# A change to a kernel

A Trainium2 kernel in raw Bass. Each change is traced through the code before it is run; then its result is given, and at the end why.

## The inputs

From the reference program:

~~~python
D_MODEL = 1024
BATCH = 1
SEQ = 512
DEPTH = 2
GRID_W = 64
CTX_LEN = 256
N_MIXERS = 2
N_SSD_LAYERS = (DEPTH + N_MIXERS - 1) // N_MIXERS
N_ATTN_LAYERS = DEPTH // N_MIXERS
EPS = 1e-6
SSD_EXPAND = 2
D_INNER = SSD_EXPAND * D_MODEL
SSD_HEADDIM = 64
SSD_HEADS = D_INNER // SSD_HEADDIM
SSD_GROUPS = 8
SSD_HPG = SSD_HEADS // SSD_GROUPS
D_STATE = 128
CONV_W = 5
SSD_CHUNK = 128
CONV_DIM = D_INNER + 2 * SSD_GROUPS * D_STATE
SSD_IN_DIM = 2 * D_INNER + 2 * SSD_GROUPS * D_STATE + 2 * SSD_HEADS
HEAD_DIM = 64
N_Q_HEADS = D_MODEL // HEAD_DIM
N_KV_HEADS = 4
Q_PER_KV = N_Q_HEADS // N_KV_HEADS
D_ATTN = N_Q_HEADS * HEAD_DIM
QKV_DIM = (N_Q_HEADS + 2 * N_KV_HEADS) * HEAD_DIM
ROPE_AXIS_DIM = HEAD_DIM // 2
ROPE_THETA = 10000.0
Q_BLOCK = 128
N_EXPERTS = 16
D_EXPERT = D_MODEL
EC_CAPACITY = 2
DEPTH_2 = 1
CHUNK = 64
N_MEM = 256
BRANCH_WIDTH = 512
N_BRANCH = 3
LRU_WIDTH = BRANCH_WIDTH
LRU_BLOCKS = 8
LRU_BLOCK = LRU_WIDTH // LRU_BLOCKS
CONV_WIDTH = 4
LRU_C = 8.0
def setup_inputs(seed=0):
    out = dict(first_inputs(seed))
    for name, value in second_inputs(seed + 1).items():
        if name != "x":
            out[name + "_2"] = value
    return out
def setup_inputs(seed=0):
    import zlib
    import numpy as np
    out = dict(_drawn_inputs(seed))
    spreads = {}
    factors = {'attn_q_norm_w': 8.0,
     'attn_k_norm_w': 8.0,
     'lru_b_a_2': 22.642,
     'lru_b_x_2': 8.0,
     'pool_scale_2': 4.909,
     'b_gate_2': 8.0,
     'g_mix_post_2': 3.454,
     'g_mem_pre_2': 4.44,
     'g_mem_kv_2': 2.959,
     'g_mem_post_2': 13.894,
     'g_ffn_pre_2': 11.422,
     'g_ffn_post_2': 22.021}
    for name, (base, spread) in spreads.items():
        noise = np.random.default_rng([zlib.crc32(name.encode()), seed]).standard_normal(out[name].shape)
        drawn = base * np.exp(spread * noise) if base else spread * noise
        out[name] = __import__('jax').numpy.asarray(drawn.astype(out[name].dtype))
    for name, factor in factors.items():
        out[name] = (out[name] * factor).astype(out[name].dtype)
    return out
~~~

## The kernel

This version passes the check below. Parts that the changes do not touch are left out, as marked.

~~~python
# ... lines 1 to 3 stand in the diff
from concourse import mybir
F32 = mybir.dt.float32
F32R = mybir.dt.float32r
BF16 = mybir.dt.bfloat16
ALU = mybir.AluOpType
ACT = mybir.ActivationFunctionType
AX = mybir.AxisListType
P = 128
D = 1024
KD = D // P
LAT, CTX = 512, 256
NL, NC = LAT // P, CTX // P
NT = NL + NC
# ... lines 17 to 19 left out
DI = 2048
H = 32
HD = 64
G = 8
HPG = H // G
NS = 128
# ... lines 26 to 29 left out
E = 16
# ... lines 31 to 39 left out
CUT = 2 * HALF
BLOCKS = SLOT // CUT
CUTS = 4
# ... lines 43 to 49 left out
class Ring:
# ... lines 51 to 59 left out
        self.hi, self.lo = env.hi, env.lo
# ... lines 61 to 66 left out
    def take(self, marks):
        first, before = len(self.ends), self.marks
        for m in marks:
            self.marks += m
            self.ends.append([(self.done, self.marks)])
        return first, before
    def take_cut(self, chunks):
        before, blocks_before, out = self.marks, self.blocks_p, []
        self.done_ahead, self.ahead = self.ahead, 0
        for blocks in chunks:
            if isinstance(blocks, int):
                self.marks += blocks
                self.ends.append([(self.done, self.marks)])
                continue
            for ks, cols, marks in blocks:
                self.marks += marks
                self.blocks_p += 1
                out.append((len(self.ends), ks, cols, self.marks))
            self.ends.append([(self.low_p, self.blocks_p)])
        return out, before, blocks_before
    def cut_high(self, eng, blocks, views, m):
        k, ks, cols, _ = blocks[m]
        if m == 0 or blocks[m - 1][0] != k:
            self.wait(eng, k)
        if m >= CUTS:
            eng.wait_ge(self.done, blocks[m - CUTS][3])
        src, hi = views[k][:, ks, cols], self.part(self.hi, m, ks, cols)
        if eng is self.act:
            return eng.activation(hi, src, ACT.Copy)
        return eng.tensor_copy(hi, src)
    def cut_low(self, pool, blocks, views, m):
        k, ks, cols, _ = blocks[m]
        hi, lo = self.part(self.hi, m, ks, cols), self.part(self.lo, m, ks, cols)
# ... lines 100 to 138 left out
class Feed:
# ... lines 140 to 143 left out
    def load(self, sp, layer, e, c):
# ... lines 145 to 150 left out
        dst = self.slots[c].rearrange("p (k n) -> p k n", k=src.shape[1])
        sp.dma_start(dst, src).then_inc(self.landed[c], 16)
    def wait(self, eng, layer, e, c):
        eng.wait_ge(self.landed[c], 16 * (layer * E + e + 1))
    def block(self, c, b):
        return self.slots[c][:, b * CUT:(b + 1) * CUT]
class Stage:
    def __init__(self, env, base):
        self.env = env
        self.at = base
    def __enter__(self):
        self.es = ExitStack()
# ... lines 163 to 167 left out
    def sb(self, name, shape):
        size = int(np.prod(shape[1:]))
        self.at += size
        assert self.at <= AREA, (name, self.at)
        return carve(self.env, self.at - size, shape)
    def sbr(self, name, shape, dtype=F32R):
        self.at = -(-self.at // 8) * 8
        self.at += int(np.prod(shape[1:]))
        return carve_r(self.env, f"{name}_{self.env.stage}", self.at - int(np.prod(shape[1:])), shape, dtype)
    def sem(self, name):
        num = self.bank[self.n]
        self.n += 1
        return self.es.enter_context(self.env.nc.semaphore(f"{name}_{self.env.stage}", num))
# ... lines 181 to 198 left out
def carve_r(env, name, at, shape, dtype=F32R):
# ... lines 200 to 215 left out
def setup(env):
    nc, ins = env.nc, env.ins
    with Stage(env, 0) as st:
# ... lines 219 to 235 left out
        ps = env.ps
# ... lines 237 to 268 left out
        def _(pe):
            pe.wait_ge(masks, 2)
            pe.wait_ge(loaded, 16 * (len(pieces) + 1))
            for t in range(tiles):
                pe.transpose(ps[:, t, 0:P], rows[:, t, :], env.ident[:]).then_inc(turned, 1)
# ... lines 274 to 289 left out
def col(env, name, i=0):
    a = env.col_at[name] + i
    return env.cols[:, a:a + 1]
class Modulate:
    def __init__(self, env, st, chunks, banks, keep=()):
        self.env, self.chunks, self.banks, self.keep = env, chunks, banks, keep
# ... lines 296 to 322 left out
    def products(self, pe, i, k):
        env, bank = self.env, self.banks[0]
# ... lines 325 to 330 left out
        for q in range(KD):
            j = 32 * (q % 4)
            mm = pe.matmul(env.ps[j:j + 32, bank, :], self.cond[:, q, :], w[:, q, :], start=q < 4, stop=q >= 4,
                           skip_group_check=True)
        mm.then_inc(env.mod_used, 1)
    def copy(self, act, i):
# ... lines 337 to 339 left out
        act.activation(self.part, self.env.ps[:, self.banks[0], :], ACT.Copy).then_inc(self.copied, 1)
# ... lines 341 to 357 left out
    def file(self, dve, i):
        env, (layer, c) = self.env, self.chunks[i]
        q = {0: 0, 1: 1, 3: 2, 4: 3}.get(c // 2)
        dve.wait_ge(self.turned, i + 1)
        if q is not None:
            v = env.ps[:, self.banks[1], 0:8].rearrange("p (k v) -> p v k", v=2)
            dst = env.modc[:, q, :, 4 * (c % 2):4 * (c % 2) + 4]
# ... lines 365 to 377 left out
def prologue(env, base, hT):
    ps, ring = env.ps, env.ring_
    x, (hh, hl) = env.x0, hT
    mc = lambda q, u, k: env.modc[:, q, u, k:k + 1]
    groups = [(o, m, u, k) for a in (0, 4) for o, m, u in ((0, LAT, 0), (LAT, CTX, 1)) for k in range(a, a + 4)]
    with Stage(env, base) as st:
# ... lines 384 to 397 left out
        def _(pool):
            mod.prepare(pool)
            for n, (o, m, u, k) in enumerate(groups):
                pool.wait_ge(out, n + 1)
                pool.tensor_copy(hh[:, k, o:o + m], whole[:, n % 4, 0:m]).then_inc(high, 1)
# ... lines 403 to 455 left out
        def _(dve):
# ... lines 457 to 463 left out
            for n, (o, m, u, k) in enumerate(groups):
# ... lines 465 to 471 left out
                dve.tensor_tensor(hl[:, k, o:o + m], whole[:, n % 4, 0:m], hh[:, k, o:o + m], ALU.subtract).then_inc(low, 1)
# ... lines 473 to 476 left out
        mm = pe.matmul(out, a, b, start=start and n == 0, stop=stop and n == 2)
    return mm
def norm_turn(env, base, src, hT, groups, width=D, token_out=None, load=None, keep=None, ssd=False, ahead=()):
    parts = isinstance(hT, tuple)
    ps, ring = env.ps, env.ring_
    nt = sum(g[1] for g in groups)
    kd = width // P
    with Stage(env, base) as st:
        if ssd:
            xb, zb, dsk = st.sb("x_tiles", [P, 2, width]), st.sb("z_tiles", [P, 2, width]), st.sb("d_skip", [P, H])
# ... lines 487 to 500 left out
        d_in, dx, gated = st.sem("d_in"), st.sem("d_times_x"), st.sem("gated")
# ... lines 502 to 505 left out
        def _(sp):
# ... lines 507 to 509 left out
            if ssd:
                sp.dma_start(dsk, env.ins["ssd_D"].rearrange("a h -> (a h)").partition_broadcast(P)).then_inc(d_in, 16)
# ... lines 512 to 523 left out
        def _(pool):
            if ssd:
                pool.wait_ge(d_in, 16)
                for i in range(nt):
                    pool.wait_ge(xt_in[i % 2], 16 * (i // 2 + 1))
                    v = xb[:, i % 2, :].rearrange("p (h e) -> p h e", e=HD)
                    pool.tensor_tensor(v, v, dsk.unsqueeze(2).broadcast_to([P, H, HD]), ALU.mult).then_inc(dx, 1)
# ... lines 531 to 533 left out
        def _(act):
            for i in range(nt + 2):
# ... lines 536 to 546 left out
                if ssd and i >= 2:
                    act.wait_ge(inverse, i - 1)
                    act.activation(xn[:, i - 2, :], src[:, t0 + i - 2, :], ACT.Copy, scale=rstd[:, i - 2:i - 1]).then_inc(scaled, 1)
            n = 0
            for gi, (_, m, sc, sh) in enumerate(groups):
                for k in range(kd):
                    if parts and not sh:
                        act.wait_ge(turned, n + 1)
                        o = groups[gi][0] * P
                        act.activation(hT[0][:, k, o:o + m * P], ps[:, n % 8, 0:m * P], ACT.Copy, scale=sc(k)).then_inc(high, 1)
                    elif parts:
# ... lines 558 to 560 left out
                        act.activation(whole[:, n % 2, 0:m * P], ps[:, n % 8, 0:m * P], ACT.Identity,
                                       scale=sc(k), bias=sh(k) if sh else 0.0).then_inc(out[n % 2], 1)
                    elif k % 2 == 1:
                        act.wait_ge(turned, n + 1)
                        o = groups[gi][0] * P
                        act.activation(hT[:, k, o:o + m * P], ps[:, n % 8, 0:m * P], ACT.Identity,
                                       scale=sc(k), bias=sh(k) if sh else 0.0).then_inc(out[1], 1)
                    n += 1
        @block.vector
        def _(dve):
            for i in range(nt + 2):
                if ssd and i < nt:
                    y = src[:, t0 + i, :]
                    dve.wait_ge(dx, i + 1)
# ... lines 575 to 642 left out
def ssd_project(env, t, base):
    ps, ring, ins = env.ps, env.ring_, env.ins
    nz, nx = DI // HALF, (DI + 2 * G * NS) // HALF
    ft = nx * 4
    with Stage(env, base) as st:
# ... lines 648 to 668 left out
        parts = [[(all_k, slice(0, 2 * H), 2)]] + [marked(HALF)] * nz + [[(all_k, slice(f * P, (f + 1) * P), 2) for f in range(4)]] * nx
# ... lines 670 to 682 left out
        def _(sp):
# ... lines 684 to 691 left out
            for f in range(ft):
                if f % 4 == 0:
                    load(sp, nz + 1 + f // 4)
                if f >= 16:
                    sp.wait_ge(silu, f + 1)
                    dst = env.bt_dram if f < 24 else env.ct_dram
                    sp.dma_start(dst[:, f % 8, :], sx[:, f % 2, :]).then_inc(fm_out[f % 2], 16)
                if 1 <= f <= 24:
                    q_ = f - 1
                    sp.wait_ge(filed, f)
                    dst, a = (env.x_dram, q_ * P) if q_ < 16 else (env.b_dram, (q_ - 16) * P)
# ... lines 703 to 788 left out
        def _(act):
            for j, (o, w_) in enumerate(two_w):
                act.wait_ge(ring.done, m0 + closed[j])
                act.activation(sx[0:2 * H, 0, o:o + w_], ps[0:2 * H, 5 - j, 0:w_], ACT.Copy).then_inc(out, 1)
            act.wait_ge(alog_in, 16)
            act.activation(alog[:], alog[:], ACT.Exp).then_inc(a_exp, 1)
            act.wait_ge(dt_turned, 1)
            act.activation(raw[:], ps[:, 5, 0:NT * 2 * H], ACT.Copy).then_inc(dt_raw, 1)
            act.wait_ge(dt_neg, 1)
            act.activation(e[:], e[:], ACT.Exp).then_inc(dt_exp, 1)
# ... lines 799 to 807 left out
            for f in range(ft):
                if f >= 2:
                    act.wait_ge(conv, f - 1)
                for j, (o, m, at) in enumerate(((0, LAT, PADL), (LAT, CTX, LATP + PADL))):
                    g = g0 + 2 * f + j
                    act.wait_ge(ring.done, m0 + closed[g])
                    act.activation(pad[:, f % 2, at:at + m], ps[:, (g - g0) % 4, 0:m], ACT.Copy).then_inc(out, 1)
# ... lines 815 to 819 left out
                dst = sx[:, f % 2, :]
                act.activation(dst[:, 0:LAT], cv[:, f % 2, 0:LAT], ACT.Silu)
                act.activation(dst[:, LAT:TOK], cv[:, f % 2, LATP:LATP + CTX], ACT.Silu)
# ... lines 823 to 826 left out
        def _(dve):
# ... lines 828 to 830 left out
            dve.tensor_tensor(r3, r3, env.dtb[:].unsqueeze(1).broadcast_to([P, NT, 2 * H]), ALU.add)
# ... lines 832 to 841 left out
            dve.tensor_tensor(t.a[:], t.dt[:], alog[:].unsqueeze(1).broadcast_to([P, NT, 2 * H]), ALU.mult)
# ... lines 843 to 854 left out
            for f in range(ft):
# ... lines 856 to 866 left out
                for j in range(1, TAPS):
                    dve.drain()
                    last = dve.scalar_tensor_tensor(c, pad[:, f % 2, j:j + width], col(env, "ssd_conv_w", j * 32 + f), c,
                                                    ALU.mult, ALU.add)
                last.then_inc(conv, 1)
                if 1 <= f <= 24:
                    file(f - 1)
            mod.file(dve, mod.n - 1)
def ssd_scan(env, t, base):
# ... lines 876 to 881 stand in the diff
        ct = st.sb("c_features", [P, 2, G * P])
        bk = st.sb("b_tokens", [P, 2, G * NS])
        xde = st.sb("x_dt_decayed", [P, 2, DI])
        nacum = st.sb("log_dt_minus_acum", [P, NT, 2 * H])
        lndt = st.sb("log_dt", [P, NT, 2 * H])
        ea = st.sb("exp_acum", [P, NT, 2 * H])
# ... lines 888 to 917 stand in the diff
                sp.dma_start(v(bt, m), env.bt_dram[:, :, tok]).then_inc(in_s[m % 2], 16)
                sp.dma_start(v(ct, m), env.ct_dram[:, :, tok]).then_inc(in_s[m % 2], 16)
                sp.dma_start(bk[:, m % 2, :], env.b_dram[c, :, :]).then_inc(in_s[m % 2], 16)
                if m == 1:
                    env.ring_.load_to(sp, len(env.ring_.ends) + SLOTS)
        @block.tensor
        def _(pe):
            af = flat(t.a[:])
            for b, lhs in enumerate((env.tri[:, 0, :], env.tri[:, 1, :], env.tri[:, 2, :], env.tri[:, 3, :], env.ones[:])):
                mm = pe.matmul(ps[:, b, 0:NT * 2 * H], lhs, af, start=True, stop=True)
            mm.then_inc(sums, 1)
            for c in range(NT):
                for d in range(2):
# ... lines 931 to 981 stand in the diff
            act.wait_ge(sums, 1)
            f = lambda x, d: x[:, :, d * H:(d + 1) * H]
            v = lambda b, d: ps[:, b, 0:NT * 2 * H].rearrange("p (t h) -> p t h", t=NT)[:, :, d * H:(d + 1) * H]
            for d in range(2):
                act.activation(f(ea, d), v(d, d), ACT.Exp)
                act.activation(f(de, d), v(2 + d, d), ACT.Exp)
                act.activation(f(dec, d), v(4, d), ACT.Exp)
            act.drain().then_inc(sums_e, 1)
            act.wait_ge(acT_s, 1)
# ... lines 991 to 1008 stand in the diff
            hv = lambda x: x.rearrange("p (h e) -> p h e", e=HD)
            def scale_x(m, g0, g1):
                d, i, c = steps[m]
                if g0 == 0:
                    pool.wait_ge(in_s[m % 2], 64 * (m // 2 + 1))
                w = slice(g0 * W, g1 * W)
                n_h = (g1 - g0) * HPG
                sp_ = lambda x: x[:, c, d * H + g0 * HPG:d * H + g1 * HPG].unsqueeze(2).broadcast_to([P, n_h, HD])
                last = pool.tensor_tensor(hv(xde[:, m % 2, w]), hv(xs[:, m % 2, w]), sp_(de), ALU.mult)
                if g1 == G:
                    last.then_inc(xd_s, 1)
# ... lines 1020 to 1044 stand in the diff
                hs = slice(d * H, (d + 1) * H)
                dve.scalar_tensor_tensor(nacum[:, :, hs], v, -1.0, lndt[:, :, hs], ALU.mult, ALU.add)
            dve.tensor_tensor(de, de, t.dt[:], ALU.mult)
            dve.drain().then_inc(sums_v, 1)
# ... lines 1049 to 1087 stand in the diff
    with Stage(env, base) as st:
        spread = st.sb("row_weights", [P, D])
        o = st.sb("product", [P, NL, D])
        junk = st.sb("squares", [P, HALF])
        ss = st.sb("mean_squares", [P, 3, NL])
        row_in, x_in, squared, eps_in = st.sem("row_in"), st.sem("x_in"), st.sem("squared"), st.sem("eps_in")
        rooted, summed, stored = st.sem("rooted"), st.sem("rows_summed"), st.sem("rows_stored")
# ... lines 1095 to 1129 left out
        def _(act):
            def square(n, j):
                act.wait_ge(ring.done, closed(n, j))
                act.drain()
                act.activation(junk, ps[:, 4 * n + j, :], ACT.Square, scale=float(D) ** -0.5,
# ... lines 1135 to 1187 left out
def gate_turn(env, base, y, rstd, parts):
    ps, ring = env.ps, env.ring_
    order = list(reversed(range(NT)))
    with Stage(env, base) as st:
# ... lines 1192 to 1223 left out
        def _(act):
            for p, i in enumerate(order):
# ... lines 1226 to 1229 left out
                for b in range(4):
                    act.wait_ge(turned, 4 * p + b + 1)
                    act.activation(quad(parts[i][0], b), bank(p, b), ACT.Copy).then_inc(high, 1)
# ... lines 1233 to 1245 left out
def ssd_out(env, base, X, rstd, parts, gates, load):
    ps, ring = env.ps, env.ring_
    kd, pairs = 2 * KD, KD
    per = pairs - 1 + NT
    with Stage(env, base) as st:
# ... lines 1251 to 1282 left out
        def _(act):
            for m, (k, ks, cols, _) in enumerate(cuts):
                if m == 0 or cuts[m - 1][0] != k:
                    ring.wait(act, k)
                if m >= CUTS:
                    act.wait_ge(ring.done, cuts[m - CUTS][3])
# ... lines 1289 to 1318 left out
def dispatch(env, layer, X, nt):
    ps = env.ps
# ... lines 1321 to 1324 left out
    with Stage(env, X_END) as st:
# ... lines 1326 to 1390 left out
        def _(pe):
# ... lines 1392 to 1425 left out
            pe.transpose(ps[0:PICK[0], 1, 64:64 + rows], val, env.ident[0:rows, 0:rows]).then_inc(by_slot, 1)
        @block.scalar
        def _(act):
            for i in range(nt):
                act.wait_ge(turned, 2 * i + 1)
                act.activation(xT[:, 0:4, i * P:(i + 1) * P], ps[:, 2 * (i % 3), :].rearrange("p (k t) -> p k t", k=4),
                               ACT.Copy).then_inc(out_a, 1)
                act.drain()
                act.activation(junk, X[:, i, :], ACT.Square, scale=float(D) ** -0.5, accum_out=ss[:, i:i + 1]).then_inc(squared, 1)
# ... lines 1435 to 1437 left out
            act.activation(lg, lg, ACT.Exp).then_inc(exped, 1)
        @block.vector
        def _(dve):
# ... lines 1441 to 1486 left out
            for u, (o, m) in enumerate(segs):
                last = dve.tensor_tensor(aff[:, 0:m, 32 * u:32 * u + E], lg[:, o:o + m, :],
# ... lines 1489 to 1512 left out
def experts(env, layer, X, nt):
    ps, ring, feed = env.ps, env.ring_, env.feed
    segs = [(0, PICK[0], 0)] + ([(PICK[0], PICK[1], 1)] if nt > NL else [])
    S = sum(s[1] for s in segs)
# ... lines 1517 to 1519 left out
    with Stage(env, 0) as st:
# ... lines 1521 to 1534 left out
        y_s, g2_in, back = st.sem("rows_ready"), st.sem("row_gates_in"), st.sem("rows_back")
        block = st.block()
        part = lambda x, more, m: x[:, m % DEEP, :] if m % DEEP < CUTS else more[:, m % DEEP - CUTS, :]
        hi, lo = (lambda m: part(env.hi, hi2, m)), (lambda m: part(env.lo, lo2, m))
# ... lines 1539 to 1734 left out
def project(env, base, jobs, mix=None):
    ps, ring = env.ps, env.ring_
    with Stage(env, base) as st:
# ... lines 1738 to 1742 left out
        if mix is not None:
# ... lines 1744 to 1746 left out
            zeroed, w_in, neg, ex = st.sem("blocks_zeroed"), st.sem("blocks_in"), st.sem("negated"), st.sem("exponent")
        block = st.block()
        @block.sync
        def _(sp):
            ring.load_to(sp, len(ring.ends) + SLOTS)
            if mix is not None:
                sp.wait_ge(zeroed, 1)
                for m, name in enumerate(("lru_w_a_2", "lru_w_x_2")):
                    for b in range(2):
                        src = env.ins[name][0].rearrange("(c b) i j -> b i c j", b=2)[b]
                        dst = mix.wg[b * 64:(b + 1) * 64, m, :].rearrange("p (c j) -> p c j", c=4)[:, :, b * 64:(b + 1) * 64]
# ... lines 1758 to 1852 left out
def copy_to(dst, func=ACT.Copy):
    return lambda act, s: act.activation(dst, s, func)
def attend_masked_pairs(env, base, q, k, v, mask, oT, scale):
    ps = env.ps
# ... lines 1857 to 1918 left out
            def exponentials(n):
                act.wait_ge(shift, n + 1)
                if n >= 2:
                    act.wait_ge(turned, 2 * (n - 1))
                for r in range(2):
                    act.activation(prob[:, n % 2, r, 0:keys(n)], both(n)[:, r, :], ACT.Exp, scale=scale,
                                   bias=stat[:, n % 4, 1, r:r + 1], accum_out=stat[:, n % 4, 2, r:r + 1]).then_inc(exped, 1)
# ... lines 1926 to 1960 left out
    ps = env.ps
# ... lines 1962 to 2073 left out
def attend_pairs(env, base, pairs, keys, scale):
    ps = env.ps
    kt = keys // P
    n_units = NL * len(pairs)
    with Stage(env, base) as st:
# ... lines 2079 to 2102 left out
        def _(pe):
# ... lines 2104 to 2126 left out
            def output(n):
# ... lines 2128 to 2134 left out
                for t in range(kt):
                    for r in range(2):
                        b = r * keys + t * P
                        pe.matmul(ps[rows[r], 6 + m % 2, a:a + P], vs[t], pT[:, n % 2, b:b + P], start=t == 0, stop=t == kt - 1,
                                  skip_group_check=True)
# ... lines 2140 to 2154 left out
        def _(act):
            def exponentials(n):
                act.wait_ge(shift, n + 1)
                if n >= 2:
                    act.wait_ge(turned, 3 * (n - 1))
                for r in range(2):
                    act.activation(prob[:, n % 2, head(r)], spot(n, r * keys, (r + 1) * keys), ACT.Exp, scale=scale,
                                   bias=one(n, r, 1), accum_out=one(n, r, 2)).then_inc(exped, 1)
# ... lines 2163 to 2221 left out
def project_qkv(env, base, q, kv, h, qT, kT):
    ps, ins, ring = env.ps, env.ins, env.ring_
# ... lines 2224 to 2226 left out
    with Stage(env, base) as st:
# ... lines 2228 to 2254 left out
        def evacuate(eng, n):
            dst = kT[:, turns[n][1], :] if turns[n][0] is kv else qT[:, turns[n][1], :]
# ... lines 2257 to 2280 left out
        def _(pe):
            def turn(n):
# ... lines 2283 to 2289 left out
                for t in range(nt):
                    w = slice(t * P, (t + 1) * P)
                    if src is kv:
                        for r in range(2):
                            tr = pe.matmul(v[r * HD:(r + 1) * HD, w], kv[:, t, j * HD:(j + 1) * HD], env.ident[:], start=True, stop=True,
                                           skip_group_check=True)
# ... lines 2296 to 2372 left out
        def _(dve):
# ... lines 2374 to 2378 left out
            def scale(j, x, nt, nh, wait):
# ... lines 2380 to 2443 left out
def norm_rows(env, base, X, nt, weight):
    with Stage(env, base) as st:
# ... lines 2446 to 2454 left out
        def _(act):
            for t in range(nt):
                act.drain()
                act.activation(junk, X[:, t, :], ACT.Square, scale=float(D) ** -0.5, accum_out=ss[:, t:t + 1]).then_inc(squared, 1)
# ... lines 2459 to 2472 left out
    def __init__(self, env, st, h, chunks, banks, bufs, gs=None):
        ring = env.ring_
        self.env, self.h, self.chunks, self.banks, self.bufs = env, h, chunks, banks, bufs
        self.n = 4 * len(chunks)
        self.gs = st.sb("gates", [P, bufs, LAT]) if gs is None else gs
# ... lines 2478 to 2493 left out
        hi, lo = (ring.part(x, u, ALL_K, tile(u % 4)) for x in (ring.hi, ring.lo))
# ... lines 2495 to 2518 left out
    ps, ins = env.ps, env.ins
# ... lines 2520 to 2594 left out
def index_masks(env, base, qi, ki, wi, mask, pooled, yT, r, h, chunks):
    ps = env.ps
    heads, chunk, top_k = 8, 64, 128
    with Stage(env, base) as st:
# ... lines 2599 to 2601 left out
        w8 = st.sb("weights", [P, NL, heads])
# ... lines 2603 to 2607 left out
        order = [(t, h) for t in range(NL) for h in range(heads)]
# ... lines 2609 to 2613 left out
        def _(pe):
# ... lines 2615 to 2627 left out
            pe.wait_ge(relu, len(order))
# ... lines 2629 to 2635 left out
        def _(act):
            def relus(a, b):
                for n in range(a, b):
# ... lines 2639 to 2642 left out
                    act.activation(r[:, n % 4, 0:(t + 1) * P], ps[:, n % 4, 0:(t + 1) * P], ACT.Relu, scale=64 ** -0.5).then_inc(relu, 1)
# ... lines 2644 to 2684 left out
def merge(env, base, branches, acc, merged):
    ps, ring = env.ps, env.ring_
    with Stage(env, base) as st:
        gs = st.sb("gates", [P, 2, 4, LAT])
# ... lines 2689 to 2694 left out
        def _(sp):
            for c in range(6):
                if c >= 2:
                    sp.wait_ge(used, 4 * (c - 1))
                sp.dma_start(gs[:, c % 2, :, :], env.gate_dram[4 * c:4 * c + 4, :, :].rearrange("f p t -> p f t")).then_inc(gates_in[c % 2], 16)
# ... lines 2700 to 2717 left out
        def _(dve):
            for c in range(6):
                dg, n = c // 3, c % 3
                dve.wait_ge(gates_in[c % 2], 16 * (c // 2 + 1))
                for f in range(4):
                    dve.wait_ge(ring.done, m0 + 4 * c + f + 1)
                    m = acc[:, f, :]
                    dst = m if n == 0 else tmp[:, f % 2, :]
                    if n == 0:
                        dve.drain()
                    dve.tensor_tensor(dst, gs[:, c % 2, f, :], ps[:, 4 * (c % 2) + f, :], ALU.mult).then_inc(used, 1)
# ... lines 2729 to 2737 left out
def ffn_hidden(env, base, h, a):
    ps, ring = env.ps, env.ring_
    tiles = FF // P
    sizes = [min(4, tiles - 4 * c) for c in range(-(-tiles // 4))]
    with Stage(env, base) as st:
        sg = st.sb("silu_gate", [P, 4, LAT])
        whole = st.sbr("hidden", [P, 2, LAT], F32)
# ... lines 2745 to 2792 left out
def build(nc, ins, out):
    env = Env()
    env.nc, env.ins, env.out, env.stage, env.col_at = nc, ins, out, 0, {}
    def dram(name, shape):
        return nc.dram_tensor(name, shape, F32).ap()
    env.mod_dram = dram("mod_rows_dram", (2, 2, 6 * D))
    env.gate_dram = dram("gate_dram", (24, P, LAT))
    env.rows_dram = dram("rows_dram", (NL, P, D))
    env.xn_dram = [dram(f"normed_rows{i}", (n, D)) for i, n in enumerate((TOK, LAT))]
    env.sum_dram = [dram(f"summed_rows{i}", (n, D)) for i, n in enumerate((TOK, LAT))]
    env.z_dram = dram("z_dram", (NT, P, DI))
    env.x_dram = dram("x_dram", (NT, P, DI))
    env.b_dram = dram("b_dram", (NT, P, G * NS))
    env.bt_dram = dram("bt_dram", (P, G, TOK))
    env.ct_dram = dram("ct_dram", (P, G, TOK))
    def kview(w, cols):
        return w[:, cols].rearrange("(k p) n -> p k n", p=P)
    with ExitStack() as es:
        sb = lambda name, shape: es.enter_context(nc.sbuf_tensor(name, shape, F32))
# ... lines 2812 to 2819 stand in the diff
        env.gates = sb("picked_gates", [PICKS, E])
        env.ident_b = es.enter_context(nc.sbuf_tensor("identity_bf16", [P, P], BF16))
        env.mask_b = es.enter_context(nc.sbuf_tensor("order_mask", [P, 2, P], BF16))
        env.tri = sb("triangles", [P, 4, P])
        env.cond, env.modc = sb("conditions", [P, KD, 2]), sb("modulation_columns", [P, 4, 2, KD])
        env.dtb, env.zero = sb("dt_bias", [P, 2 * H]), sb("zero", [P, 8])
        env.ps = es.enter_context(nc.psum_tensor("ps", [P, 8, HALF], F32))
        env.landed = [es.enter_context(nc.semaphore(f"slot{i}_landed")) for i in range(SLOTS)]
        env.marks = es.enter_context(nc.semaphore("matmul_marks"))
        env.mod_used, env.mods = es.enter_context(nc.semaphore("mod_chunks_used")), 0
        env.x0_in = es.enter_context(nc.semaphore("first_rows_in"))
        env.cut_sems = [es.enter_context(nc.semaphore(n)) for n in ("low_parts_by_pool", "high_parts_by_marks")]
        env.fed = [es.enter_context(nc.semaphore(f"expert_chunk{i}_landed")) for i in range(CHUNKS)]
        env.gathered = [es.enter_context(nc.semaphore(f"{n}_rows_gathered")) for n in ("even", "odd")]
        env.added = es.enter_context(nc.semaphore("expert_rows_added"))
        banks = []
        for b in range(2):
            held = ExitStack()
            nums = [held.enter_context(nc.semaphore(f"bank{b}_{i}")).num for i in range(32)]
            banks.append((held, nums))
        env.sem_banks = [nums for _, nums in banks]
        for held, _ in banks:
# ... lines 2842 to 2847 left out
        nx = DI + 2 * G * NS
# ... lines 2849 to 2853 left out
        for n in range(2):
            for c in range(2):
                chunks.append(kview(w[c * D:(c + 1) * D, :], slice(n * HALF, (n + 1) * HALF)))
# ... lines 2857 to 2859 left out
        moe_at.append(len(chunks))
# ... lines 2861 to 2874 left out
        for n in range(2):
            for a in range(0, FF, D):
                chunks.append(kview(w[a:min(a + D, FF), :], slice(n * HALF, (n + 1) * HALF)))
        moe_at.append(len(chunks))
        env.ring_, env.moe_at = Ring(env, chunks), moe_at
        env.ring_.limit = moe_at[0]
        env.feed = Feed(env)
        X = carve(env, 0, [P, NT, D])
# ... lines 2883 to 2886 left out
        t.hh, t.hl = (carve_r(env, "h_parts", base + n * KD * TOK, [P, KD, TOK]) for n in range(2))
# ... lines 2888 to 2890 left out
        env.x0, env.xin = carve(env, b1, [P, NT, D]), [src for _, src in xin]
        setup(env)
        prologue(env, b1 + NT * D, (t.hh, t.hl))
# ... lines 2894 to 2898 left out
        yT = [tuple(carve_r(env, "y_parts", spot(i) + n * DI, [P, 2 * KD, P]) for n in range(2)) for i in range(NT)]
# ... lines 2900 to 2919 left out
        project_add(env, at, X, oT, KD, gate=env.mod_dram[1, 0, 2 * D:3 * D])
# ... lines 2921 to 2933 left out
        def wide(name, pad, func=ACT.Copy):
            def copies(f):
                dst = part[name][:, f, pad:pad + LAT]
# ... lines 2937 to 2966 left out
        NM = 2
# ... lines 2968 to 2980 left out
        heads = [(qT[:, h, :], kT[:, h, :], [v[:, m, h * P:(h + 1) * P] for m in range(NM)], tuple(x[:, h, :] for x in oT)) for h in range(4)]
        attend_heads(env, at, heads, NM * P, P ** -0.5, P)
        project_add(env, at, X, oT, 4, norm=ins["g_mem_post_2"][0])
# ... lines 2984 to 3018 left out
~~~

## The check

Each version is built for the chip and then run in the instruction-level simulator with its race detector on. The run must end, and the outputs must be finite and agree with the reference within bounds. A version can fail by a data race, a semaphore race, a deadlock, NaN or inf, wrong values, a read of memory that it has not written, or a refusal by the build. The simulator fills memory that was never written with NaN and refuses most reads of bytes that still belong to an earlier tile. The race detector takes semaphore waits and drains, with what follows from them, as order. Queue order serves between TensorE's matmuls and transposes, except in the row-tile case below; on another engine it does not order a compute instruction's write after an earlier compute instruction's read, whatever the distance. It also counts as data races, when nothing orders them, two engines on one PSUM bank and 32-partition quadrant, reads included; two matmuls from different row tiles of one tiling mode into one bank and quadrant; and two Pool instructions in which different Q7 cores both read or both write the same 16 partitions, the cores being counted from each operand's start partition. A wait on an engine's compute instruction covers its earlier compute instructions. Most reads of SBUF or PSUM bytes last written under another tensor's name are refused, padding included.

## Change 1, to the kernel above

~~~diff
--- before.py
+++ after.py
@@ -1,3 +1,4 @@
+import itertools
 from contextlib import ExitStack
 import numpy as np
 import concourse.bass as bass
@@ -876,6 +877,21 @@
     ps = env.ps
     W = HPG * HD
     W4 = HPG * P
+    steps = []
+    for d, order in ((0, (4, 5, 0, 1, 2, 3)), (1, (5, 4, 3, 2, 1, 0))):
+        for i, c in enumerate(order):
+            steps.append((d, i, c))
+    units = [(m, d, i, c, g) for m, (d, i, c) in enumerate(steps) for g in range(G)]
+    full = [n for n, (m, d, i, c, g) in enumerate(units) if g % 2 == d]
+    nth = {n: u for u, n in enumerate(full)}
+    slim = [n for n, (m, d, i, c, g) in enumerate(units) if n not in nth and i > 0]
+    slim_nth = {n: u for u, n in enumerate(slim)}
+    has_y = lambda n: n in nth or n in slim_nth
+    has_state = lambda n: units[n][2] < NT - 1
+    so_far = lambda test: list(itertools.accumulate(int(test(n)) for n in range(len(units))))
+    y_count, st_count = so_far(has_y), so_far(has_state)
+    add_count = so_far(lambda n: units[n][1] == 1 and has_y(n))
+    scaled_steps = [m for m, (d, i, c) in enumerate(steps) if i < NT - 1]
     with Stage(env, base) as st:
         xs = st.sb("x_tokens", [P, 2, DI])
         bt = st.sb("b_features", [P, 2, G * P])
@@ -888,30 +904,38 @@
         de = st.sb("decay_to_end", [P, NT, 2 * H])
         dec = st.sb("chunk_decay", [P, NT, 2 * H])
         state = st.sb("state", [P, DI])
-        ex = st.sb("segment_exp", [P, 2, W4])
-        acT, sel = st.sbr("acum_turned_parts", [P, NT, P]), st.sbr("pick_head_rows", [P, 2 * H])
+        ex = env.parts[:, 0, 0:6 * W4].rearrange("p (b d w) -> p b d w", b=3, d=2)
+        acB = env.nc.alloc_sbuf_tensor_at("acum_by_blocks", [P, NT, W4], F32R, offset=env.parts_at + 4 * CUTS * CUT)
+        acT, sel = st.sbr("acum_turned_parts", [P, NT, P]), st.sbr("pick_group_rows", [P, 2 * G])
+        picks, blocks_ = st.sb("group_rows", [P, 2 * G]), st.sb("block_of_row", [P, HPG])
         dsk, dx = st.sb("d_skip", [P, H]), st.sb("d_times_x", [P, W])
         d_in, skip_s = st.sem("d_in"), st.sem("skip_added")
-        y1 = st.sb("y_off", [P, 2, W])
+        y1, ys = st.sb("y_off", [P, W]), st.sb("y_slim", [P, 2, W])
         y2 = st.sb("y_sum", [P, 2, W])
         acT_s, acT_h, acT_l = st.sem("acum_turned"), st.sem("acum_turned_high"), st.sem("acum_turned_low")
+        blocked = st.sem("acum_by_blocks")
         sums, sums_e, sums_v = st.sem("sums"), st.sem("sums_exp"), st.sem("sums_neg")
         cb_s, bc_s, exp_s, mt_s = st.sem("cb"), st.sem("acum_spread"), st.sem("segments"), st.sem("weights_ready")
-        diag_s, y2_s, yadd_s = st.sem("y_parts"), st.sem("y_summed"), st.sem("y_added")
+        y_s, full_s, slim_s, yadd_s = st.sem("y_parts"), st.sem("full_y_summed"), st.sem("slim_y_scaled"), st.sem("y_added")
         in_s = [st.sem("even_chunk_in"), st.sem("odd_chunk_in")]
         st_s, new_s, xd_s = st.sem("state_part"), st.sem("state_new"), st.sem("x_scaled")
         block = st.block()
-        steps = []
-        for d, order in ((0, (4, 5, 0, 1, 2, 3)), (1, (5, 4, 3, 2, 1, 0))):
-            for i, c in enumerate(order):
-                steps.append((d, i, c))
+        spread_at = lambda u, d: ps[:, (2 * u + d) % 3, :]
+        cb_at = ps[:, 3, 0:P]
+        state_at = lambda k: ps[:, 6 + k % 2, 0:W]
+        def y_free(eng, n):
+            if n in nth:
+                eng.wait_ge(full_s, nth[n] + 1)
+            elif n in slim_nth:
+                eng.wait_ge(slim_s, slim_nth[n] + 1)
         @block.sync
         def _(sp):
             sp.dma_start(dsk, env.ins["ssd_D"].rearrange("a h -> (a h)").partition_broadcast(P)).then_inc(d_in, 16)
             v = lambda x, m: x[:, m % 2, :].rearrange("p (g c) -> p g c", g=G)
             for m, (d, i, c) in enumerate(steps):
                 if m >= 2:
-                    sp.wait_ge(st_s, (m - 1) * G)
+                    sp.wait_ge(y_s, y_count[(m - 1) * G - 1])
+                    sp.wait_ge(st_s, st_count[(m - 1) * G - 1])
                     sp.wait_ge(skip_s, min(m - 1, NT) * G)
                 tok = slice(c * P, (c + 1) * P)
                 sp.dma_start(xs[:, m % 2, :], env.x_dram[c, :, :]).then_inc(in_s[m % 2], 16)
@@ -931,51 +955,61 @@
                     mm = pe.matmul(ps[d * H:(d + 1) * H, 5 + c // 4, c % 4 * P:(c % 4 + 1) * P], t.a[:, c, d * H:(d + 1) * H],
                                    env.tri[:, d, :], start=True, stop=True)
             mm.then_inc(acT_s, 1)
-            pe.wait_ge(acT_h, 1)
-            pe.wait_ge(acT_l, 1)
+            pe.wait_ge(blocked, 1)
             pe.wait_ge(sums_e, 1)
             pe.wait_ge(sums_v, 1)
-            def front(n, m, d, c, g):
-                if g == 0:
+            def front(u):
+                if u >= len(full):
+                    return
+                m, _, i, c, g = units[full[u]]
+                if u % 4 == 0:
                     pe.wait_ge(in_s[m % 2], 64 * (m // 2 + 1))
+                for d in range(2):
+                    if 2 * u + d >= 3:
+                        pe.wait_ge(exp_s, 2 * u + d - 2)
+                    pe.matmul(spread_at(u, d), env.ident_b[:], env.mask_b[:, d:d + 1, :].broadcast_to([P, HPG, P]),
+                              start=True, stop=False, skip_group_check=True)
+                    k = d * G + g
+                    pe.matmul(spread_at(u, d), sel[:, k:k + 1].broadcast_to([P, P]), acB[:, c, :], start=False, stop=True,
+                              skip_group_check=True).then_inc(bc_s, 1)
+            def cb(u):
+                if u >= len(full):
+                    return
+                m, _, _, _, g = units[full[u]]
+                gs = slice(g * P, (g + 1) * P)
+                pe.matmul(cb_at, bt[:, m % 2, gs], ct[:, m % 2, gs], start=True, stop=True).then_inc(cb_s, 1)
+            def back(n):
+                m, d, i, c, g = units[n]
                 gs = slice(g * P, (g + 1) * P)
                 if n >= 2:
-                    pe.wait_ge(mt_s, n - 1)
-                pe.matmul(ps[:, n % 2, 0:P], bt[:, m % 2, gs], ct[:, m % 2, gs], start=True, stop=True).then_inc(cb_s, 1)
-                if n >= 2:
-                    pe.wait_ge(exp_s, n - 1)
-                pe.matmul(ps[:, 2 + n % 2, :], env.ident_b[:], env.mask_b[:, d:d + 1, :].broadcast_to([P, HPG, P]),
-                          start=True, stop=False, skip_group_check=True)
-                for h in range(HPG):
-                    hh = d * H + g * HPG + h
-                    mm = pe.matmul(ps[:, 2 + n % 2, h * P:(h + 1) * P], sel[:, hh:hh + 1].broadcast_to([P, P]),
-                                   acT[:, c, :], start=False, stop=True, skip_group_check=True)
-                mm.then_inc(bc_s, 1)
-            def back(n, m, d, i, c, g):
-                gs = slice(g * P, (g + 1) * P)
-                if n >= 2:
-                    pe.wait_ge(y2_s, n - 1)
+                    y_free(pe, n - 2)
                 if i > 0:
-                    if n >= G:
-                        pe.wait_ge(new_s, n - G + 1)
-                    pe.matmul(ps[:, 4 + n % 2, 0:W], ct[:, m % 2, gs], state[:, g * W:(g + 1) * W],
-                              start=True, stop=True)
-                pe.wait_ge(xd_s, m + 1)
-                pe.wait_ge(mt_s, n + 1)
-                for h in range(HPG):
-                    mm = pe.matmul(ps[:, 4 + n % 2, W + h * HD:W + (h + 1) * HD], ex[:, n % 2, h * P:(h + 1) * P],
-                                   xs[:, m % 2, (g * HPG + h) * HD:(g * HPG + h + 1) * HD], start=True, stop=True)
-                mm.then_inc(diag_s, 1)
-                if n >= 2:
-                    pe.wait_ge(new_s, n - 1)
-                pe.matmul(ps[:, 6 + n % 2, 0:W], bk[:, m % 2, gs], xde[:, m % 2, g * W:(g + 1) * W],
-                          start=True, stop=True).then_inc(st_s, 1)
-            todo = [(m, d, i, c, g) for m, (d, i, c) in enumerate(steps) for g in range(G)]
-            front(0, 0, todo[0][1], todo[0][3], 0)
-            for n, (m, d, i, c, g) in enumerate(todo):
-                if n + 1 < len(todo):
-                    front(n + 1, todo[n + 1][0], todo[n + 1][1], todo[n + 1][3], todo[n + 1][4])
-                back(n, m, d, i, c, g)
+                    pe.wait_ge(new_s, st_count[n - G])
+                    mm = pe.matmul(ps[:, 4 + n % 2, 0:W], ct[:, m % 2, gs], state[:, g * W:(g + 1) * W],
+                                   start=True, stop=True)
+                if n in nth:
+                    u = nth[n]
+                    pe.wait_ge(mt_s, u + 1)
+                    for h in range(HPG):
+                        mm = pe.matmul(ps[:, 4 + n % 2, W + h * HD:W + (h + 1) * HD], ex[:, u % 3, 0, h * P:(h + 1) * P],
+                                       xs[:, m % 2, (g * HPG + h) * HD:(g * HPG + h + 1) * HD], start=True, stop=True)
+                if has_y(n):
+                    mm.then_inc(y_s, 1)
+                if n in nth:
+                    cb(nth[n] + 1)
+                if has_state(n):
+                    if st_count[n] > 2:
+                        pe.wait_ge(new_s, st_count[n] - 2)
+                    pe.wait_ge(xd_s, scaled_steps.index(m) + 1)
+                    pe.matmul(state_at(st_count[n]), bk[:, m % 2, gs], xde[:, m % 2, g * W:(g + 1) * W],
+                              start=True, stop=True).then_inc(st_s, 1)
+            front(0)
+            cb(0)
+            front(1)
+            for n in range(len(units)):
+                if n in nth:
+                    front(nth[n] + 2)
+                back(n)
         @block.scalar
         def _(act):
             act.activation(lndt, t.dt[:], ACT.Ln)
@@ -991,18 +1025,34 @@
             act.activation(flat(acT[0:2 * H]), flat(ps[0:2 * H, 5:7, :])[:, 0:NT * P], ACT.Copy)
             act.drain().then_inc(acT_h, 1)
             act.wait_ge(sums_v, 1)
-            n = 0
-            for d, i, c in steps:
-                for g in range(G):
-                    act.wait_ge(bc_s, n + 1)
-                    if n >= 2:
-                        act.wait_ge(diag_s, n - 1)
+            def exponentials(u):
+                if u >= len(full):
+                    return
+                _, _, i, c, g = units[full[u]]
+                if u >= 3:
+                    act.wait_ge(y_s, y_count[full[u - 3]])
+                for d in range(2):
+                    act.wait_ge(bc_s, 2 * u + d + 1)
                     for h in range(HPG):
                         hh = d * H + g * HPG + h
-                        last = act.activation(ex[:, n % 2, h * P:(h + 1) * P], ps[:, 2 + n % 2, h * P:(h + 1) * P], ACT.Exp,
+                        last = act.activation(ex[:, u % 3, d, h * P:(h + 1) * P], spread_at(u, d)[:, h * P:(h + 1) * P], ACT.Exp,
                                               bias=nacum[:, c, hh:hh + 1])
                     last.then_inc(exp_s, 1)
-                    n += 1
+            exponentials(0)
+            exponentials(1)
+            for n, (m, d, i, c, g) in enumerate(units):
+                if n in nth:
+                    exponentials(nth[n] + 2)
+                elif n in slim_nth:
+                    k = slim_nth[n]
+                    act.wait_ge(y_s, y_count[n])
+                    if d == 1 and k >= 2 and units[slim[k - 2]][1] == 1:
+                        act.wait_ge(yadd_s, add_count[slim[k - 2]])
+                    for h in range(HPG):
+                        w, hh = slice(h * HD, (h + 1) * HD), g * HPG + h
+                        dst = t.y[:, c, hh * HD:(hh + 1) * HD] if d == 0 else ys[:, k % 2, w]
+                        last = act.activation(dst, ps[:, 4 + n % 2, w], ACT.Copy, scale=ea[:, c, d * H + hh:d * H + hh + 1])
+                    last.then_inc(slim_s, 1)
         @block.gpsimd
         def _(pool):
             pool.wait_ge(sums_v, 1)
@@ -1020,25 +1070,31 @@
             scale_x(0, 0, G)
             scale_x(1, 0, G)
             pool.wait_ge(d_in, 16)
-            for m, (d, i, c) in enumerate(steps):
-                for g in range(G):
-                    n = m * G + g
-                    yv = t.y[:, c, g * W:(g + 1) * W]
-                    if d == 0:
+            for n, (m, d, i, c, g) in enumerate(units):
+                yv = t.y[:, c, g * W:(g + 1) * W]
+                if d == 0:
+                    dst = dx if has_y(n) else yv
+                    pool.drain()
+                    last = pool.tensor_tensor(hv(dst), hv(xs[:, m % 2, g * W:(g + 1) * W]),
+                                              dsk[:, g * HPG:(g + 1) * HPG].unsqueeze(2).broadcast_to([P, HPG, HD]), ALU.mult)
+                    if has_y(n):
                         pool.drain()
-                        pool.tensor_tensor(hv(dx), hv(xs[:, m % 2, g * W:(g + 1) * W]),
-                                           dsk[:, g * HPG:(g + 1) * HPG].unsqueeze(2).broadcast_to([P, HPG, HD]), ALU.mult)
-                        pool.drain()
-                        pool.wait_ge(y2_s, n + 1)
-                        pool.tensor_tensor(yv, yv, dx, ALU.add).then_inc(skip_s, 1)
-                    else:
-                        pool.wait_ge(y2_s, n + 1)
-                        pool.tensor_tensor(yv, yv, y2[:, n % 2, :], ALU.add).then_inc(yadd_s, 1)
-                    if m >= 1 and m + 1 < len(steps) and 3 <= g < 7:
-                        scale_x(m + 1, 2 * (g - 3), 2 * (g - 3) + 2)
+                        y_free(pool, n)
+                        last = pool.tensor_tensor(yv, yv, dx, ALU.add)
+                    last.then_inc(skip_s, 1)
+                elif has_y(n):
+                    y_free(pool, n)
+                    pool.tensor_tensor(yv, yv, y2[:, nth[n] % 2, :] if n in nth else ys[:, slim_nth[n] % 2, :], ALU.add).then_inc(yadd_s, 1)
+                if m >= 1 and m + 1 in scaled_steps and 3 <= g < 7:
+                    scale_x(m + 1, 2 * (g - 3), 2 * (g - 3) + 2)
         @block.vector
         def _(dve):
-            dve.tensor_tensor(sel, env.ident[:, 0:2 * H], env.ident[:, 2 * H:P], ALU.add)
+            dve.tensor_reduce(blocks_, env.ident[:].rearrange("p (j h) -> p h j", h=HPG), AX.X, ALU.add)
+            dve.tensor_reduce(picks, env.ident[:, 0:2 * H].rearrange("p (g h) -> p g h", h=HPG), AX.X, ALU.add)
+            dve.drain()
+            dve.tensor_reduce(y1[:, 0:2 * G], env.ident[:, 2 * H:P].rearrange("p (g h) -> p g h", h=HPG), AX.X, ALU.add)
+            dve.drain()
+            dve.tensor_tensor(sel, picks, y1[:, 0:2 * G], ALU.add)
             dve.wait_ge(sums_e, 1)
             for d in range(2):
                 v = ps[:, d, 0:NT * 2 * H].rearrange("p (t h) -> p t h", t=NT)[:, :, d * H:(d + 1) * H]
@@ -1049,39 +1105,46 @@
             dve.wait_ge(acT_h, 1)
             dve.tensor_tensor(flat(acT[2 * H:P]), flat(ps[0:2 * H, 5:7, :])[:, 0:NT * P], flat(acT[0:2 * H]), ALU.subtract)
             dve.drain().then_inc(acT_l, 1)
+            for h in range(HPG):
+                dve.tensor_scalar(acB[:, :, h * P:(h + 1) * P], acT, blocks_[:, h:h + 1], None, ALU.mult)
+            dve.drain().then_inc(blocked, 1)
             four = lambda x, e: x.rearrange("p (h e) -> p h e", e=e)
-            def weights(n):
-                dve.wait_ge(cb_s, n + 1)
-                dve.wait_ge(exp_s, n + 1)
-                dve.tensor_tensor(four(ex[:, n % 2, :], P), four(ex[:, n % 2, :], P),
-                                  ps[:, n % 2, 0:P].unsqueeze(1).broadcast_to([P, HPG, P]), ALU.mult).then_inc(mt_s, 1)
-            n = 0
+            def weights(u):
+                if u >= len(full):
+                    return
+                a, b = ex[:, u % 3, 0, :], ex[:, u % 3, 1, :]
+                dve.wait_ge(cb_s, u + 1)
+                dve.wait_ge(exp_s, 2 * u + 2)
+                dve.tensor_tensor(a, a, b, ALU.add)
+                dve.drain()
+                dve.tensor_tensor(four(a, P), four(a, P), cb_at.unsqueeze(1).broadcast_to([P, HPG, P]), ALU.mult).then_inc(mt_s, 1)
             weights(0)
-            for d, i, c in steps:
-                for g in range(G):
-                    hs = d * H + g * HPG
-                    heads = lambda x: x[:, c, hs:hs + HPG].unsqueeze(2).broadcast_to([P, HPG, HD])
-                    if n + 1 < len(steps) * G:
-                        weights(n + 1)
-                    if n >= G * NT + 2:
-                        dve.wait_ge(yadd_s, n - G * NT - 1)
-                    dst = t.y[:, c, g * W:(g + 1) * W] if d == 0 else y2[:, n % 2, :]
-                    dve.wait_ge(diag_s, n + 1)
+            for n, (m, d, i, c, g) in enumerate(units):
+                hs = d * H + g * HPG
+                heads = lambda x: x[:, c, hs:hs + HPG].unsqueeze(2).broadcast_to([P, HPG, HD])
+                if n in nth:
+                    u = nth[n]
+                    if d == 1 and u >= 2 and units[full[u - 2]][1] == 1:
+                        dve.wait_ge(yadd_s, add_count[full[u - 2]])
+                    dst = t.y[:, c, g * W:(g + 1) * W] if d == 0 else y2[:, u % 2, :]
+                    dve.wait_ge(y_s, y_count[n])
                     if i > 0:
-                        dve.tensor_tensor(four(y1[:, n % 2, :], HD), four(ps[:, 4 + n % 2, 0:W], HD), heads(ea), ALU.mult)
+                        dve.tensor_tensor(four(y1, HD), four(ps[:, 4 + n % 2, 0:W], HD), heads(ea), ALU.mult)
                         dve.drain()
-                        dve.tensor_tensor(dst, ps[:, 4 + n % 2, W:2 * W], y1[:, n % 2, :], ALU.add).then_inc(y2_s, 1)
+                        dve.tensor_tensor(dst, ps[:, 4 + n % 2, W:2 * W], y1, ALU.add).then_inc(full_s, 1)
                     else:
-                        dve.tensor_copy(dst, ps[:, 4 + n % 2, W:2 * W]).then_inc(y2_s, 1)
-                    dve.wait_ge(st_s, n + 1)
-                    sv = state[:, g * W:(g + 1) * W]
+                        dve.tensor_copy(dst, ps[:, 4 + n % 2, W:2 * W]).then_inc(full_s, 1)
+                if has_state(n):
+                    dve.wait_ge(st_s, st_count[n])
+                    sv, new = state[:, g * W:(g + 1) * W], state_at(st_count[n])
                     if i > 0:
                         dve.tensor_tensor(four(sv, HD), four(sv, HD), heads(dec), ALU.mult)
                         dve.drain()
-                        dve.tensor_tensor(sv, ps[:, 6 + n % 2, 0:W], sv, ALU.add).then_inc(new_s, 1)
+                        dve.tensor_tensor(sv, new, sv, ALU.add).then_inc(new_s, 1)
                     else:
-                        dve.tensor_copy(sv, ps[:, 6 + n % 2, 0:W]).then_inc(new_s, 1)
-                    n += 1
+                        dve.tensor_copy(sv, new).then_inc(new_s, 1)
+                if n in nth:
+                    weights(nth[n] + 1)
 def project_add(env, base, X, hT, kd, gate=None, norm=None, load=None, out=None):
     ps, ring = env.ps, env.ring_
     nk = -(-kd // KD)
@@ -2812,8 +2875,10 @@
         env.tiles, env.area_at = 0, -(-nc.sbuf_base // 32) * 32
         env.area = sb("area", [P, AREA])
         env.ring = sb("ring", [P, SLOTS, SLOT])
-        env.hi = es.enter_context(nc.sbuf_tensor("weights_high", [P, CUTS, CUT], F32R))
-        env.lo = es.enter_context(nc.sbuf_tensor("weights_low", [P, CUTS, CUT], F32R))
+        env.parts_at = -(-nc.sbuf_base // 32) * 32
+        env.parts = sb("weight_parts", [P, 2, CUTS * CUT])
+        env.hi = nc.alloc_sbuf_tensor_at("weights_high", [P, CUTS, CUT], F32R, offset=env.parts_at)
+        env.lo = nc.alloc_sbuf_tensor_at("weights_low", [P, CUTS, CUT], F32R, offset=env.parts_at + 4 * CUTS * CUT)
         env.cols = sb("param_columns", [P, 3 * P])
         env.ident, env.ones, env.iota = sb("identity", [P, P]), sb("ones", [P, P]), sb("iota", [P, 16])
         env.picks = es.enter_context(nc.sbuf_tensor("picked_rows", [PICKS, E], mybir.dt.uint32))
~~~

### Trace

1. Hunks in order.
   - `itertools` is imported.
   - `steps`, `units`, `full`, `slim` and running counts are built before the stage.
   - `ex` moves into `env.parts` half 0. `acB` is a named tensor over half 1. `sel` shrinks to 16 columns; `picks`, `blocks_` and `ys` are new; `y1` loses a buffer. New semaphores are `blocked`, `y_s`, `full_s` and `slim_s`. PSUM banks become 0-2 spread, 3 cb, 4-5 y, 6-7 state.
   - SP waits on `y_s` and `st_s` counts.
   - PE is split into `front`, `cb` and `back`. ACT gains the slim scaling, Pool skips unscaled steps, and DVE builds `sel` and `acB`.
   - `build` allocates `weight_parts` and places `hi` and `lo` inside it.

2. Algebra. There are 12 steps and 96 units. Full units are even g for d=0 and odd g for d=1, 48 in all. Each adds both directions' exponentials, then multiplies by C·B and x, so every (c, g) gets both diagonals exactly once. Slim units (i > 0) give only the state term. Units 1,3,5,7 have no y, and there Pool writes `yv` = D·x itself. Units 48,50,52,54 add nothing. The sums match the old result.

3. Spread operands. `blocks_[p,h]` is 1 where p%4 = h. `picks` plus the shifted `y1` gives `sel[p,k]` = 1 where (p%64)//4 = k. Row d·32+4g+h has k = d·8+g, which is the code's `k = d * G + g`. The product with `acB[:, c, :]` thus yields high plus low of each head in its own 128 columns, 512 columns in one bank. Multiplying F32R values by 0 or 1 does not change them. Drains separate the reduces from the `sel` add, and `blocked` follows all of it, so dropping PE's `acT_h`/`acT_l` waits loses nothing: DVE waited `acT_h` itself.

4. Memory. A bank holds 512 floats, so CUT is 1024 and each half of `weight_parts` is 4096 floats. `ex` takes 6·512 = 3072 and `acB` takes 6·512 = 3072, so both fit. Are they read under the name that wrote them? ACT writes all of `ex[.., d, ..]` as `weight_parts` before DVE and PE read it; DVE writes every `acB` column before PE reads. Later `hi`/`lo` users cut again: `ssd_out` starts its cuts at m=0. Whether any cut is held ahead across this stage lies in left-out lines. Area use falls (1024 and 256 floats gone, 512 plus small added). Semaphores here number 22 against a bank of 32.

5. Spread banks. With q = 2u+d, bank q%3 was last read by exponential q-3, and PE waits `exp_s` ≥ q-2, exactly that one. Trip u=1, d=1: q=3 waits 1. The earlier sums in banks 0-4 were read by ACT (`sums_e`) and DVE (`sums_v`), both waited on. Banks 5 and 6 were read for `acT` before `blocked`.

6. Bank 3 is now single. `cb(u+1)` is issued after `back` of u has passed `pe.wait_ge(mt_s, u + 1)`, which is DVE's last read of bank 3. That is closed.

7. Banks 4-5. Unit n waits `y_free(n - 2)`. Suspicion: what if n-2 has no y? Unit 56 writes bank 4 and unit 54 has none; the last user is 46, but `back(48)` already executed `y_free(pe, 46)` although it writes nothing. Unit 9 is bank 5's first y use. Both are sound.

8. State. `state_at(st_count[n])` alternates, and PE waits `new_s` ≥ count-2. Unit 8 waits `new_s` ≥ `st_count[0]` = 1. Unit 56 waits `st_count[48]` = 41, the increment of unit 48. DVE overwrites `sv` only after `st_s`, which covers that unit's earlier y matmul.

9. DVE reuse of the single `y1`: its next write follows an earlier read on the same engine. Between them stands `weights(nth[n] + 1)`, whose `dve.drain()` lies after the y read. The last u has no successor. `weights` itself drains between add and multiply, and the multiply has one PSUM input, as the Trainium skill's PSUM page requires.

10. `ex` ring of three. `exponentials(u)` waits `y_s` at `full[u-3]`, PE's read of that slot; DVE's reads come earlier through `mt_s`.

11. Removed scaling for steps 5 and 11 also removes Pool's `in_s` wait. Pool at unit 40 reads `xs[:, 1]` for m=5 before `y_free(pool, 40)`. Is that load ordered? PE calls `front(20)` at unit 36, whose u%4 = 0 waits `in_s[1]` ≥ 192. Pool at unit 39 waited `slim_s`, which ACT gave after `y_s` of unit 39, which PE produced after that wait. The chain orders the read. Step 11 has d=1, so Pool reads no `xs`.

12. `xd_s` increments once each for steps 0-4 and 6-10, matching `scaled_steps.index(m)+1`. `scale_x(6)` overwrites `xde[:, 0]` from m=5, g=3, after a slim wait for unit 43, past PE's reads in step 4.

13. SP at m waits y and state counts through step m-2. At m=2, `y_count[7]` = 4 and `st_count[7]` = 8, which covers unit 7's state read. Step 5 has no state matmul, and its last unit 47 has y. `skip_s` reaches 48 and covers Pool's D·x reads. PE's `in_s` waits for m=7 come at unit 53, before unit 56 reads `ct`.

14. Addition to y. `ys[k%2]` and `y2[u%2]` are rewritten after `add_count` of the unit two back, when that one was d=1. Pool's own write of unit 47 is reread at m=8; SP waited `skip_s` 48 for m=7's DMA and Pool waited that DMA, so they are ordered. Earlier d=0 writes have drains after them.

15. Deadlock. ACT at unit 0 needs `bc_s` 6 from `front(2)`, issued before `back(0)`; `front(2)` needs `exp_s` 3, given by `exponentials(0)` and `(1)`. At unit 10, `front(7)` needs `exp_s` 13, done by ACT at unit 8, before its slim wait on unit 9, which PE has issued. DVE's `weights(u+1)` needs `cb(u+1)`, issued before that unit's state matmul. The switch at units 46-49 follows the same pattern. No cycle appears.

16. Weighing. No fault was traced. The riskiest access is Pool's read of `xs` in step 5 without its own load wait; it is closed by `pe.wait_ge(in_s[m % 2], 64 * (m // 2 + 1))` through `y_s` and `slim_s`. What remains is hidden code around `hi`/`lo` and the argument order of `tensor_reduce`, on which the Trainium skill does not say. The forecast is a pass.

Verdict before the run: it passes the check (chance of passing: 83 in 100).

### Result

The version passed the check. It also gave the right result on a Trainium2 chip.

## Why change 1 passed

A near version failed with a data race:

~~~text
RaceCondition: Single-core race (core 0)
WRITE(area) without proper synchronization with prior op READ(area) which is Pool instruction #261, but this WRITE is only synchronized with Pool instructions through #260.
Prior Instruction I-6900 :  PL TensorTensor wait:S[full_y_summed_4]>=25 out=[dt.float32@area_set+11264:[[34848, 128], [1, 256]]] in=[dt.float32@area_set+11264:[[34848, 128], [1, 256]], dt.float32@area_set+33220:[[34848, 128], [1, 256]]] op=AluOpType.add  update:S[y_added_4]++1
Current Instruction I-7410 : DVE TensorCopy wait:S[y_parts_4]>=47 out=[dt.float32@area_set+33220:[[34848, 128], [1, 256]]] in=[dt.float32@ps_set+2816:[[4096, 128], [1, 256]]]  update:S[full_y_summed_4]++1
~~~

From that version to this one:

~~~diff
--- before.py
+++ after.py
@@ -1047,6 +1047,6 @@
                     k = slim_nth[n]
                     act.wait_ge(y_s, y_count[n])
-                    if d == 1 and add_count[n] > 4:
-                        act.wait_ge(yadd_s, add_count[n] - 4)
+                    if d == 1 and k >= 2 and units[slim[k - 2]][1] == 1:
+                        act.wait_ge(yadd_s, add_count[slim[k - 2]])
                     for h in range(HPG):
                         w, hh = slice(h * HD, (h + 1) * HD), g * HPG + h
@@ -1125,6 +1125,6 @@
                 if n in nth:
                     u = nth[n]
-                    if d == 1 and add_count[n] > 4:
-                        dve.wait_ge(yadd_s, add_count[n] - 4)
+                    if d == 1 and u >= 2 and units[full[u - 2]][1] == 1:
+                        dve.wait_ge(yadd_s, add_count[full[u - 2]])
                     dst = t.y[:, c, g * W:(g + 1) * W] if d == 0 else y2[:, u % 2, :]
                     dve.wait_ge(y_s, y_count[n])
~~~

`y2` and `ys` have two slots each, so a backward unit may rewrite a slot only after Pool has added the last unit that used it. In step 6, at i = 0, only units 49, 51, 53 and 55 have a y. They hold u = 24 to 27 and `add_count` 1 to 4.

The near version's Vector wait, `add_count[n] > 4`, counts additions of both kinds and assumes full and slim units alternate. Unit 53 (u = 26) has `add_count` 3, so it waits for nothing, yet needs unit 49's addition, count 1. Units 55 and 57 fall short too: 55 needs 2 and waits for none, 57 needs 3 and waits for 2, though there PE's `xd_s` wait for step 7, raised by Pool after unit 53's addition, orders the rewrite anyway; from unit 59 the old number is right.

The message fits: Pool's add waits `full_y_summed` ≥ 25, which is u = 24, and reads +33220; the Vector copy waits `y_parts` ≥ 47, which is unit 53, and writes +33220. Pool is known only through #260, so the read #261 is unordered.

Here `dve.wait_ge(yadd_s, add_count[full[u - 2]])` takes the count from the slot's last user: 1, 2, 3 for those units. The rule is in the code's slot index, `u % 2`, and the checker's message.

The trace in hindsight. Step 14 decided it: it closes `ys` and `y2` by the addition of "the unit two back", which is what the printed waits take, but without running units 53, 55 and 57, where the near version's wait falls short. Step 16 ranked the step-5 `xs` read as riskiest instead; that chain through unit 36's `front(20)` also holds. Step 4 left open cuts held ahead in left-out lines, and step 16 the argument order of `tensor_reduce`; the passing run and the right chip result show neither broke this version.

To carry over. When a two-slot buffer's reuse wait is derived from a shared running count, check it for the units at the switch where some kinds of unit are absent, and take the count from the slot's actual last user rather than a constant distance.
